# Conditioned transformer block: dilated attention, state-space mixer, gated merge, squared-ReLU MLP

A Trainium2 kernel in Tile, and a series of changes to it. Each change is traced through the code, then its result is given.

The kernel runs one conditioned block over 1024 prompt tokens and 8 sample tokens, in three column chunks of 384, 384 and 264. Dense layers split weights and activations into high and low float32r parts, and TensorE accumulates three products per 128-row slice into a 512-column PSUM tile that ScalarE or VectorE then evacuates. Python generators for attention, decode, the state-space scan and the norms are pumped between dense steps, and TensorE keeps the order in which the code issues its instructions. Tags with a fixed number of slots hold the weights, chunk tiles and intermediates in SBUF, and small DRAM tiles carry data between layouts. Tile adds the semaphore waits that order engines and DMAs over each tile.

## The inputs

The reference program's inputs, by name, type and shape:

~~~text
x_prompt: float32 [1, 1024, 1024]
x_sample: float32 [8, 1, 1024]
cache_kv_g0: float32 [1, 8, 128, 2, 4, 64]
cache_kv_g1: float32 [1, 8, 512, 2, 4, 64]
cache_kv_g2: float32 [1, 8, 2048, 2, 4, 64]
state_ssm: float32 [1, 8, 32, 64, 128]
state_conv: float32 [1, 8, 3, 4096]
c_prompt: float32 [1, 1024]
c_sample: float32 [8, 1024]
rel_bias: float32 [32, 12]
w_ada: float32 [1, 1024, 6144]
b_ada: float32 [1, 6144]
norm1_g: float32 [1, 1024]
norm2_g: float32 [1, 1024]
w_in: float32 [1, 1024, 10528]
conv_w: float32 [1, 4, 4096]
conv_b: float32 [1, 4096]
dt_bias: float32 [1, 32]
a_log: float32 [1, 32]
d_skip: float32 [1, 32]
ssd_norm_g: float32 [1, 2048]
w_o_attn: float32 [1, 256, 1024]
w_o_ssd: float32 [1, 2048, 1024]
w_out: float32 [1, 1024, 1024]
w_up: float32 [1, 1024, 4096]
w_down: float32 [1, 4096, 1024]
final_g: float32 [1024]
~~~

## The kernel

This version passes the check below. Parts that the changes do not touch are left out, as marked.

~~~python
import math
from contextlib import ExitStack
import concourse.bass as bass
import concourse.tile as tile
from concourse import mybir
F32 = mybir.dt.float32
F32R = mybir.dt.float32r
I32 = mybir.dt.int32
AF = mybir.ActivationFunctionType
OP = mybir.AluOpType
AX = mybir.AxisListType
PSUM = bass.MemoryType.PSUM
DRAM = bass.MemoryType.DRAM
D = 1024
S = 1024
NB = 8
NT = S + NB
CH = [(0, 384), (384, 384), (768, 264)]
GROUPS = [(128, 1), (512, 4), (2048, 16)]
EPS = 1e-6
CKB = (19, 10)
Q_C, K_C, V_C, Z_C, X_C, B_C, C_C, DT_C, GA_C, GS_C = (
    0, 768, 1536, 2304, 4352, 6400, 7424, 8448, 8480, 9504)
R_BADA, R_N1, R_N2, R_CB, R_SG = 0, 48, 56, 64, 96
def dap(src, offset, ap):
    return bass.AP(tensor=src.tensor, offset=src.offset + offset, ap=ap)
def trunk(tc, I, O):
    nc = tc.nc
    ctx = ExitStack()
    with ctx:
        _trunk(ctx, tc, nc, I, O)
def _trunk(ctx, tc, nc, I, O):
    V, A, P, T = nc.vector, nc.scalar, nc.gpsimd, nc.tensor
    dma = nc.sync.dma_start
    ctx.enter_context(tc.manual_schedule(engines={mybir.EngineType.PE}))
    consts = ctx.enter_context(tc.tile_pool(name="consts", bufs=1))
    dram = ctx.enter_context(tc.tile_pool(name="dram", bufs=1, space=DRAM))
    psum = ctx.enter_context(tc.tile_pool(name="psum", bufs=1, space=PSUM))
    wp = ctx.enter_context(tc.tile_pool(name="wp", bufs=1))
    hp_ = ctx.enter_context(tc.tile_pool(name="hp", bufs=1))
    def ps_mm():
        return psum.tile([128, 512], F32, name="mm", tag="mm", bufs=3)
    def ps_():
        return psum.tile([128, 512], F32, name="ps", tag="ps", bufs=5)
    def h_tiles(halo=0):
        return tuple([[hp_.tile([128, nt + (halo if ci else 0)], F32R, name=p, tag=f"{p}{ci}", bufs=8)
                       for ci, (_, nt) in enumerate(CH)] for _ in range(8)] for p in ('hh', 'hl'))
    def chs(t):
        return [t[:, t0:t0 + nt] for t0, nt in CH]
# ... lines 50 to 54 left out
    def load_raw(src, r0, kt, c0, n, pool=None, bufs=None):
        if not pool:
            raws.append(raws.pop(0))
            pool, bufs = raws[-1]
        raw = pool.tile([128, 512], F32, name="wraw", tag="wraw", bufs=bufs)
        raw = raw[:, :kt * n].rearrange("p (a b) -> p a b", a=kt)
        cols = src.shape[1]
        lastw[0] = dma(raw, dap(src, r0 * cols + c0, [[cols, 128], [128 * cols, kt], [1, n]]))
        return raw
    def load_w(src, r0, kt, c0, n, side=False, into=None, raw=None):
# ... lines 65 to 68 left out
        elif side:
            hi = wp.tile([128, 256], F32R, name="shi", tag="shi", bufs=2)
            lo = wp.tile([128, 256], F32R, name="slo", tag="slo", bufs=2)
        else:
            hi = wp.tile([128, 512], F32R, name="whi", tag="whi", bufs=4)
            lo = wp.tile([128, 512], F32R, name="wlo", tag="wlo", bufs=4)
# ... lines 75 to 78 left out
    class Dense:
        def __init__(self, src, r0, c0, n, x, evac, pre=None, halo=0):
            self.a = (src, r0, c0, n, x, evac, pre)
            self.halo = halo
            self.units = self.raw = None
        def fetch(self, kt=4):
            if self.raw is None:
                src, r0, c0, n, x, *_ = self.a
                nk = self.nk = len(x[0]) if isinstance(x, tuple) else 8
                self.kt = kt
                self.raw = [load_raw(src, r0 + 128 * k, min(kt, nk - k), c0, n) for k in range(0, nk, kt)]
        def load(self, into=None, kt=4):
            if self.units is None:
                self.fetch(kt)
                src, r0, c0, n, *_ = self.a
                self.units = [None] * self.nk
                for i, raw in enumerate(self.raw):
                    k = i * self.kt
                    u = min(self.kt, self.nk - k)
                    hi, lo = load_w(src, 0, u, c0, n, into=into[i] if into else None, raw=raw)
                    self.units[k:k + u] = [(hi[:, i, :], lo[:, i, :]) for i in range(u)]
        def steps(self):
            src, r0, c0, n, x, evac, pre = self.a
            if pre:
                pre()
            xh, xl = x if isinstance(x, tuple) else x()
            nk = len(xh)
            for ci, (t0, nt) in enumerate(CH):
                idle = 0
                while gated[0] and live[ci // 2] >= CKB[ci // 2] - 1 and idle < 20:
                    clock[0] += 1
                    idle = 0 if pump(2) else idle + 1
                ps = ps_mm()
                m = nt + (self.halo if ci else 0)
                for k in range(nk):
                    wh, wl = self.units[k]
                    a, b = xh[k][ci], xl[k][ci]
                    T.matmul(ps[:n, :m], wh, a, start=(k == 0), stop=False)
                    T.matmul(ps[:n, :m], wh, b, start=False, stop=False)
                    T.matmul(ps[:n, :m], wl, a, start=False, stop=(k == nk - 1))
                evac(ci, t0, nt, ps)
                yield
# ... lines 121 to 124 left out
    def rest(n):
        t = clock[0] + n
        while clock[0] < t:
            yield 'wait'
    def pump(n):
        done = 0
        while n > 0:
            for g in list(sides):
                r = next(g, 'end')
                if r == 'end':
                    sides.remove(g)
                if r != 'wait':
                    break
            else:
                return done
            n -= 1
            done += 1
        return done
    def drain():
        while sides:
            clock[0] += 1
            pump(2)
    nxt = []
    def run(jobs, pace=0.0, after=None, ahead=1):
        credit = 0.0
        jobs = list(jobs)
        for i, job in enumerate(jobs):
            job.load()
            if i + 1 < len(jobs):
                jobs[i + 1].load()
            elif after is not None:
                after.load()
            for j in jobs[i + 2:i + 1 + ahead]:
                j.fetch()
            for _ in job.steps():
                clock[0] += 1
                credit += pace
                k = int(credit)
                credit -= k
                pump(k)
    cst = consts.tile([128, 257], F32, name="cst")
    dma(cst, I['c_masks'])
    ident, tri, ones = cst[:, :128], cst[:, 128:256], cst[:, 256:]
    vecT = consts.tile([128, 112], F32, name="vecT")
    cwT = consts.tile([128, 4, 32], F32, name="cwT")
    mod = consts.tile([128, 48, 9], F32, name="mod")
    cT = consts.tile([128, 8, 9], F32, name="cT")
    A1 = consts.tile([128, 8, 9], F32, name="A1")
    dtk = consts.tile([128, 9, 32], F32, name="dtk")
    acs = consts.tile([128, 8, 32], F32, name="acs")
    dcy = consts.tile([128, 8, 32], F32, name="dcy")
    cdk = consts.tile([128, 8, 32], F32, name="cdk")
    dsel = consts.tile([128, 16, 17], F32, name="dsel")
    att_d = dram.tile([3, 2, NT, 132], F32, name="att_d")
    xT_d = dram.tile([8, 128, NT], F32, name="xT_d")
    rep_d = dram.tile([12, 128, 384], F32, name="rep_d")
    qkv_d = dram.tile([3, 8, 768], F32, name="qkv_d")
    bc_d = dram.tile([8, 2, 8, 128], F32, name="bc_d")
    ac_d = dram.tile([2, 32, 1024], F32, name="ac_d")
    HALO = 4
    hx_ = h_tiles(HALO)
    hh, hl = hx_
    h_ = tuple([[t[:, HALO if ci else 0:] for ci, t in enumerate(r)] for r in x] for x in hx_)
    def rsqrt_cols(y, v, t):
        V.tensor_scalar(y.bitcast(I32), v.bitcast(I32), -0.5, 1597463007.0, op0=OP.mult, op1=OP.add)
        for _ in range(3):
            V.tensor_tensor(t, v, y, op=OP.mult)
            V.scalar_tensor_tensor(t, t, -0.5, y, op0=OP.mult, op1=OP.mult)
            V.scalar_tensor_tensor(y, t, 1.5, y, op0=OP.add, op1=OP.mult)
    class Mod:
        def __init__(self, q, pool, bufs):
            self.q, self.pool, self.bufs = q, pool, bufs
            self.r = {}
        def raw(self, k):
            if k < 8:
                r = self.r[k] = self.pool.tile([128, 2048], F32, name="wada", tag="wada", bufs=self.bufs)
                lastw[0] = dma(r, dap(w_ada, 128 * k * 6 * D + 2048 * self.q, [[6 * D, 128], [1, 2048]]))
        def steps(self, slow=False):
            m = self.pool.tile([128, 512], F32, name="m4", tag="m4", bufs=1)
            for k in range(self.bufs):
                self.raw(k)
            if slow:
                yield from rest(2)
            ps = ps_() if slow else ps_mm()
            V.memset(ps, 0.0)
            if not slow:
                yield
            for k in range(8):
                for j in range(4):
                    T.matmul(ps[32 * j:32 * j + 9, :], cT[:, k, :], self.r[k][:, 512 * j:512 * (j + 1)],
                             start=(k == 0), stop=(k == 7))
                self.raw(k + self.bufs)
                if slow:
                    yield from rest(2)
                else:
                    yield
            V.tensor_copy(m[:, :256], ps[:, :256])
            A.copy(m[:, 256:], ps[:, 256:])
            if slow:
                yield from rest(1)
            pt = ps_()
            for i in range(4):
                T.transpose(pt[:, i * 128:(i + 1) * 128], m[:, i * 128:(i + 1) * 128], ident)
            f0 = 16 * self.q
            V.tensor_tensor(mod[:, f0:f0 + 16, :].rearrange("p (j i) c -> p j i c", i=4),
                            pt.rearrange("p (i j c) -> p j i c", i=4, j=4)[:, :, :, :9],
                            vecT[:, R_BADA + f0:R_BADA + f0 + 16].rearrange("p (j i) -> p j i", i=4)[:, :, :, None]
                            .to_broadcast([128, 4, 4, 9]), op=OP.add)
            yield
    def rstd_cols(sq, scale, eps, pool):
        ps = ps_()
        for i in range(3):
            T.matmul(ps[:, i:i + 1], sq[:, i * 128:(i + 1) * 128], ones, start=True, stop=True)
        r = pool.tile([128, 3, 3], F32, name="rstd", tag="rstd", bufs=2)
        V.tensor_scalar(r[:, 1], ps[:, :3], scale, eps, op0=OP.mult, op1=OP.add)
        rsqrt_cols(r[:, 0], r[:, 1], r[:, 2])
        return r[:, 0]
    qk_cm = [tc.tile_pool(name="qka", bufs=1), tc.tile_pool(name="qkb", bufs=1, side="right")]
    qk = [qk_cm[0].__enter__(), None]
    dr_cm = tc.tile_pool(name="dr", bufs=1)
    dr = dr_cm.__enter__()
    dtraw = dr.tile([32, NT], F32, name="dtraw")
    def dt_evac(ci, t0, nt, ps):
        V.tensor_copy(dtraw[:, t0:t0 + nt], ps[:32, :nt])
    dj = Dense(w_in, 0, DT_C, 32, h_, dt_evac)
    p0_cm = tc.tile_pool(name="p0", bufs=1)
    p0 = p0_cm.__enter__()
    px_cm = tc.tile_pool(name="px", bufs=1)
    px = px_cm.__enter__()
    WADA = 3
    def xt_tile():
        return px.tile([128, 1024], F32, name="xt", tag="xt", bufs=5)
    def xT_tile(dt=F32):
        return px.tile([128, 768 if dt == F32 else 1024], dt, name="xT", tag="xT", bufs=4)
# ... lines 259 to 262 left out
    def load_x(ci):
        for j in range(3 * ci, 3 * ci + 3):
            x = xt_tile()
            if j < 8:
                dma(x, I['x_prompt'][0, j * 128:(j + 1) * 128, :])
            else:
                dma(x[:8], I['x_sample'].rearrange("b o d -> (b o) d"))
            xt.append(x)
    mod0 = Mod(0, p0, WADA).steps()
    v12 = xT_tile()
    v1, v2 = v12[:112, :128], v12[:, 128:256]
    dma(v1[0:48], I['b_ada'].rearrange("o (a b) -> (o a) b", b=128))
    dma(v1[48:56], I['norm1_g'].rearrange("o (a b) -> (o a) b", b=128))
    dma(v1[56:64], I['norm2_g'].rearrange("o (a b) -> (o a) b", b=128))
    dma(v1[64:96], I['conv_b'].rearrange("o (a b) -> (o a) b", b=128))
    dma(v1[96:112], I['ssd_norm_g'].rearrange("o (a b) -> (o a) b", b=128))
    dma(v2, I['conv_w'].rearrange("o k (a b) -> (o k a) b", b=128))
    ss = p0.tile([128, 9], F32, name="ss")
    V.memset(ss, 1.0)
    rs = p0.tile([128, 2, 9], F32, name="rs")
    load_x(0)
    next(mod0)
    th = xt_tile()[:9]
    A.activation(th, c9, AF.Tanh, scale=0.5)
    V.scalar_tensor_tensor(c9, th, 1.0, c9, op0=OP.add, op1=OP.mult)
    ps = ps_()
# ... lines 289 to 291 left out
    ps = ps_()
    T.transpose(ps[:, :112], v1, ident[:112, :112])
    T.transpose(ps[:, 128:256], v2, ident)
    V.tensor_copy(vecT, ps[:, :112])
    A.mul(cwT, ps[:, 128:256].rearrange("p (k f) -> p k f", k=4), 0.5)
    A.mul(vecT[:, R_CB:R_CB + 32], vecT[:, R_CB:R_CB + 32], 0.5)
    xn = {}
    def make_x(ci):
        js = range(3 * ci, 3 * ci + 3)
        t0, nt = CH[ci]
        for j in js:
            n = 128 if j < 8 else 8
            junk = xT_tile(mybir.dt.bfloat16)
            A.activation(junk[:n], xt[j][:n], AF.Square, accum_out=ss[:n, j:j + 1])
        c3 = slice(3 * ci, 3 * ci + 3)
        V.tensor_scalar(ss[:, c3], ss[:, c3], 1.0 / D, EPS, op0=OP.mult, op1=OP.add)
        rsqrt_cols(rs[:, 0, c3], ss[:, c3], rs[:, 1, c3])
        st = {}
        for k in range(8):
            if k % 2 == 0:
                st[k] = st[k + 1] = xT_tile().rearrange("p (k t) -> p k t", k=2)
            ps = ps_()
            for i, j in enumerate(js):
                n = 128 if j < 8 else 8
                T.transpose(ps[:, i * 128:i * 128 + n], xt[j][:n, k * 128:(k + 1) * 128], ident[:n, :n])
            A.copy(st[k][:, k % 2, :nt], ps[:, :nt])
        yield
        rb = ps_()
        for i, j in enumerate(js):
            T.transpose(rb[:, i * 128:(i + 1) * 128], rs[:, 0, j:j + 1].to_broadcast([128, 128]), ident)
        for k in range(8):
            x = xn[k, ci] = p0.tile([128, nt], F32, name="xn", tag=f"xn{ci}", bufs=8)
            V.tensor_tensor(x, st[k][:, k % 2, :nt], rb[:, :nt], op=OP.mult)
        yield
        for k in range(0, 8, 2):
            dma(xT_d[k:k + 2, :, t0:t0 + nt].rearrange("k p t -> p k t"), st[k][:, :, :nt])
        yield
    def make_h(ci):
        t0, nt = CH[ci]
        n = min(S, t0 + nt) - t0
        for k in range(8):
            x = xn[k, ci]
            if k % 2:
                A.activation(x[:, :n], x[:, :n], AF.Identity, bias=mod[:, k, 0:1], scale=A1[:, k, 0:1])
            else:
                V.tensor_scalar(x[:, :n], x[:, :n], A1[:, k, 0:1], mod[:, k, 0:1], op0=OP.mult, op1=OP.add)
            if nt > n:
                V.tensor_tensor(x[:, n:nt], x[:, n:nt], A1[:, k, 1:9], op=OP.mult)
                V.tensor_tensor(x[:, n:nt], x[:, n:nt], mod[:, k, 1:9], op=OP.add)
            A.copy(h_[0][k][ci], x)
            V.tensor_tensor(h_[1][k][ci], x, h_[0][k][ci], op=OP.subtract)
            if ci:
                for y, z in zip(hx_, h_):
                    A.copy(y[k][ci][:, :HALO], z[k][ci - 1][:, CH[ci - 1][1] - HALO:])
    mx = [make_x(ci) for ci in range(3)]
    next(mx[0])
    next(mod0)
    next(mx[0])
    for _ in range(7):
        next(mod0)
    ckp = None
    def ck(n=384, count=0, dt=F32):
        k = int(n <= 264)
        live[k] += count
        return ckp.tile([128, (384, 264)[k]], dt, name="ck", tag=f"ck{k}", bufs=CKB[k])
    def abig():
        return at.tile([128, NT], F32, name="big", tag="big", bufs=12)
    def bias_side():
        relb = dp.tile([33, 12], F32, name="relb")
        V.memset(relb, -1e30)
        dma(relb[:32], I['rel_bias'])
        ohs = []
        for g in range(3):
            ohs.append(dp.tile([33, 384], F32, name="oh", tag="oh", bufs=2))
            dma(ohs[g], I['c_onehot'][:, g, :])
        yield from rest(2)
        for g in range(3):
            oh = ohs[g]
            for h in range(4 * g, 4 * g + 4):
                ps = ps_()
                T.matmul(ps[:, :384], relb[:, h:h + 1].to_broadcast([33, 128]), oh, start=True, stop=True)
                st = dp.tile([128, 384], F32, name="rep", tag="oh2", bufs=2)
                V.tensor_copy(st, ps[:, :384])
                dma(rep_d[h], st)
                repped.add(h)
                if h % 2:
                    yield from rest(1)
    def attn_jobs(u, tiles):
        g, t = divmod(u, 2)
        dil = GROUPS[g][1]
        jobs = []
        for w, c in enumerate((Q_C, K_C, V_C)):
            def pre():
                while u > 1 and ats[u - 2] in sides:
                    clock[0] += 1
                    pump(2)
                tiles.append(qk[u % 2].tile([128, NT], F32, name="big", tag="big", bufs=3))
            def evac(ci, t0, nt, ps, w=w):
                dst = tiles[w]
                n = min(S, t0 + nt) - t0
                i0 = t0 // dil
                o = dst[:, :S].rearrange("p (r i) -> p i r", r=dil)[:, i0:i0 + n // dil, :]
                i = ps[:, :n].rearrange("p (i r) -> p i r", r=dil)
                if w == 0:
                    A.mul(o, i, 0.125)
                elif w == 1:
                    A.copy(o, i)
                else:
                    V.tensor_copy(o, i)
                if nt > n:
                    if w == 0:
                        V.tensor_scalar(dst[:, S:], ps[:, n:nt], 0.125, None, op0=OP.mult)
                    else:
                        V.tensor_copy(dst[:, S:], ps[:, n:nt])
                    if w == 2:
                        tiles.append('made')
            jobs.append(Dense(w_in, 0, c + g * 256 + t * 128, 128, h_, evac, pre=pre))
        return jobs
    def attn_side(u, tiles):
# ... lines 411 to 417 left out
        bias = at.tile([128, 2, 256], F32, name="bias", tag="bias", bufs=2)
# ... lines 419 to 431 left out
        def tok(j):
            kout = j == 7 if g == 0 else (j % 2 == 1 if g == 1 else True)
            kv = vtok[j] = at.tile([128, 2, 128], F32, name="kv", tag="kv", bufs=5)
# ... lines 435 to 449 left out
        def scores(j):
            nk = 128 * len(kbs[j])
            b0 = 128 if (g < 2 and nk == 128) else 0
            st = sts[j] = at.tile([128, 2, 256], F32, name="st", tag="st", bufs=4)
            o = os_[j] = at.tile([128, 132], F32, name="o", tag="o", bufs=4)
            lm = o[:, 128:132]
            nm = at.tile([128, 2], F32, name="nm", tag="nm", bufs=2)
# ... lines 457 to 468 left out
        def turn(j):
            ps = ps_()
            n = len(kbs[j])
            for kb in range(n):
                for hb in range(2):
                    i = 2 * kb + hb
                    T.transpose(ps[:, i * 128:(i + 1) * 128], sts[j][:, hb, kb * 128:(kb + 1) * 128], ident)
            pt = pts[j] = at.tile([128, 4, 128], F32, name="pt", tag="pt", bufs=2)
            (A.copy if j % 2 else V.tensor_copy)(pt.rearrange("p a b -> p (a b)")[:, :256 * n], ps[:, :256 * n])
# ... lines 478 to 497 left out
        for j in range(11):
# ... lines 499 to 502 left out
            if j == 0:
                row = at.tile([8, 3, 128], F32, name="row", tag="row", bufs=1)
# ... lines 505 to 518 left out
    def decode_attn(g):
# ... lines 520 to 525 left out
        row = dc.tile([8, 3, 256], F32, name="row", tag="row", bufs=1)
        dma(row.rearrange("p k c -> p (k c)"), qkv_d[g])
        bd = dc.tile([8, 4, 129], F32, name="bd", tag="bd", bufs=1)
        dma(bd, dap(rep_d, g * 4 * 128 * 384 + 127, [[384, 8], [128 * 384, 4], [1, 129]]))
        sc = dc.tile([128, 4, 8], F32, name="sc", tag="sc", bufs=1)
        for b in range(8):
            qb = dc.tile([128, 256], F32, name="qb", tag="qb", bufs=2)
            dma(qb, dap(qkv_d, (g * 8 + b) * 768, [[0, 128], [1, 256]]))
            kc = dc.tile([128, 256], F32, name="kc", tag="kc", bufs=4)
# ... lines 535 to 540 left out
        sm = dc.tile([8, 4, 129], F32, name="sm", tag="sm", bufs=1)
        so_ = dc.tile([8, 2, 132], F32, name="so_", tag="so_", bufs=1)
        tm = dc.tile([8, 4, 64], F32, name="tm", tag="tm", bufs=1)
        tv = tm.rearrange("p h d -> p (h d)")
        sn = dc.tile([8, 8], F32, name="sn", tag="sn", bufs=1)
# ... lines 546 to 552 left out
        mx = dc.tile([8, 4], F32, name="mx8", tag="mx8", bufs=1)
        V.tensor_reduce(mx, sm, axis=AX.X, op=OP.max)
        V.tensor_copy(so_[:, :, 130:132], mx.rearrange("p (t h) -> p t h", t=2))
        V.tensor_scalar(sn[:, 4:8], mx, -1.0, None, op0=OP.mult)
        for h in range(4):
            A.activation(sm[:, h, :], sm[:, h, :], AF.Exp, bias=sn[:, 4 + h:5 + h],
                         accum_out=so_[:, h // 2, 128 + h % 2:129 + h % 2])
        yield from rest(3)
        ps = ps_()
        for h in range(4):
            T.transpose(ps[:, h * 8:(h + 1) * 8], sm[:, h, :128], ident[:8, :8])
        pd = dc.tile([128, 8, 4], F32, name="pd", tag="pd", bufs=1)
        V.tensor_copy(pd, ps[:, :32].rearrange("p (h b) -> p b h", h=4))
        yield from rest(1)
        pu = ps_()
        vcs = {}
        def fetch(b):
            if b < 8:
                vcs[b] = dc.tile([128, 256], F32, name="vc", tag="kc", bufs=4)
                dma(vcs[b], dap(cache, b * off * 512 + 256, [[dil * 512, 128], [1, 256]]))
        for b in range(3):
            fetch(b)
        for b in range(8):
            if b % 2 == 0:
                yield from rest(1)
            fetch(b + 3)
            for t in range(2):
                T.matmul(pu[:, t * 32 + b * 4:t * 32 + b * 4 + 4], vcs[b][:, t * 128:(t + 1) * 128],
                         pd[:, b, :], start=True, stop=True)
        uT = dc.tile([128, 2, 8], F32, name="uT", tag="uT", bufs=1)
        puv = pu[:, :64].rearrange("p (t b h) -> p t b h", t=2, h=4)
        for t in range(2):
            for hb in range(2):
                V.tensor_copy(uT[hb * 64:(hb + 1) * 64, t, :],
                              puv[hb * 64:(hb + 1) * 64, t, :, 2 * t + hb])
        yield from rest(1)
        ps = ps_()
        for t in range(2):
            T.transpose(ps[:8, t * 128:(t + 1) * 128], uT[:, t, :], ident)
        V.tensor_tensor(tm, row[:, 2, :].rearrange("p (h d) -> p h d", h=4),
                        sm[:, :, 128:129].to_broadcast([8, 4, 64]), op=OP.mult)
        V.tensor_tensor(so_[:, :, :128], ps[:8, :256].rearrange("p (t c) -> p t c", t=2),
                        tv.rearrange("p (t c) -> p t c", t=2), op=OP.add)
        dma(att_d[g, :, S:, :].rearrange("t b c -> b t c"), so_)
        yield
    def dt_side(dp):
        raw = dtraw
        sel = dp.tile([32, 144], F32, name="sel")
        dma(sel, I['c_sel'])
        bdt = dp.tile([128, 2, 32], F32, name="bdt")
        dma(bdt[:, 0, :], dap(I['dt_bias'], 0, [[0, 128], [1, 32]]))
        dma(bdt[:, 1, :], dap(I['a_log'], 0, [[0, 128], [1, 32]]))
        r17 = dp.tile([32, 17], F32, name="r17")
# ... lines 606 to 611 left out
        x = dp.tile([128, 9, 32], F32, name="x")
# ... lines 613 to 616 left out
        u = dp.tile([128, 9, 32], F32, name="u")
        t = dp.tile([128, 9, 32], F32, name="t")
        t2 = dp.tile([128, 9, 32], F32, name="t2")
        p = dp.tile([128, 9, 32], F32, name="p")
# ... lines 621 to 647 left out
        es = dp.tile([8, 32], F32, name="es")
        A.activation(es, a[:8, 8, :], AF.Exp)
        yield from rest(1)
        for i in range(2):
            ar = dp.tile([32, 2, 512], F32, name="ar", tag="ar", bufs=1)
# ... lines 653 to 662 left out
        r16 = dp.tile([32, 16, 17], F32, name="r16")
# ... lines 664 to 675 left out
    def acc_tiles():
        return [accp.tile([128, NT], F32, name="acc", tag="acc", bufs=8) for _ in range(8)]
    def z_jobs(gi, tl):
        jobs = []
        for t in range(2):
            tl['z'].append([None] * 3)
            def evac(ci, t0, nt, ps, t=t):
                dst = tl['z'][t][ci] = ck(nt, 1)
                th = sa.tile([128, 384], F32, name="th", tag="th", bufs=2)
                A.activation(th[:, :nt], ps[:, :nt], AF.Tanh, scale=0.5)
                V.scalar_tensor_tensor(dst[:, :nt], th[:, :nt], 1.0, ps[:, :nt], op0=OP.add, op1=OP.mult)
                tl['nz'] += 1
            jobs.append(Dense(w_in, 0, Z_C + gi * 256 + t * 128, 128, h_, evac))
        return jobs
    def x_jobs(gi, tl):
        chans = [gi * 256, gi * 256 + 128, 2048 + gi * 128, 3072 + gi * 128]
        st = {}
        def fin():
            pt = ps_()
            for i in range(4):
                T.transpose(pt[:11, i * 128:(i + 1) * 128], st['last'][:, i, :], ident)
            for p, parts in enumerate((((chans[0], 0, 256),), ((chans[2], 0, 128), (chans[3], 128, 128)))):
                t = sa.tile([11, 256], F32, name="tail", tag="tail", bufs=2)
                A.copy(t, pt[:11, p * 256:(p + 1) * 256])
                for lo, o, n in parts:
                    dma(cpr[:, lo:lo + n], t[0:3, o:o + n])
                    dma(dap(O['conv_sample'], 2 * 4096 + lo, [[3 * 4096, 8], [1, n]]), t[3:11, o:o + n])
        tl['fin'] = fin
        jobs = []
        for i, ch in enumerate(chans):
            f = ch // 128
            tl['x'].append([None] * 3)
            def evac(ci, t0, nt, ps, i=i, f=f):
# ... lines 709 to 719 left out
                if nt > n:
                    V.scalar_tensor_tensor(acc[:, n:nt], ps[:, x0 + n:x0 + nt], w[3], cvs[:, f, :],
                                           op0=OP.mult, op1=OP.add)
                    if i == 0:
                        st['last'] = sa.tile([128, 4, 11], F32, name="last", tag="last", bufs=2)
                    A.copy(st['last'][:, i, :], ps[:, x0 + n - 3:x0 + nt])
                th = sa.tile([128, 384], F32, name="th", tag="th", bufs=2)
# ... lines 727 to 733 left out
    def ssd_sides(gi, tl):
        X, Z = tl['x'], tl['z']
        hs = slice(4 * gi, 4 * gi + 4)
        def at_(i, c):
            return X[i][c // 3][:, (c % 3) * 128:(c % 3) * 128 + 128]
        sam = slice(256, 264)
        def decode():
# ... lines 741 to 745 left out
            rb = sa.tile([11, 256], F32, name="rb", tag="tail", bufs=2)[:8].rearrange("p (k n) -> p k n", k=2)
# ... lines 747 to 752 left out
            def load(bh):
                if bh > 3:
                    return
                bc = sd.tile([128, 2, 2, 128], F32, name="bc", tag="bc", bufs=2)
                dma(bc, dap(bc_d, gi * 2048 + bh * 256, [[0, 128], [1024, 2], [128, 2], [1, 128]]))
                hs_ = []
                for t in range(2):
                    r0 = bh * 2 * 262144 + (4 * gi + 2 * t) * 8192
                    hst = sd.tile([128, 2, 128], F32, name="hst", tag="hst", bufs=3)
                    dma(hst, dap(ws, r0, [[128, 128], [262144, 2], [1, 128]]))
                    hs_.append((r0, hst))
                got[bh] = bc, hs_
            load(0)
            yield from rest(2)
            for bh in range(4):
                load(bh + 1)
                bc, hs_ = got[bh]
                for t, (r0, hst) in enumerate(hs_):
                    ds = dsel[:, 2 * gi + t, :]
                    dx = sd.tile([128, 8], F32, name="dx", tag="dx", bufs=2)
                    xcol = X[t][2][:, 256 + 2 * bh:258 + 2 * bh]
                    V.tensor_tensor(dx[:, :2], xcol, ds[:, 2 * bh:2 * bh + 2], op=OP.mult)
                    for i in range(2):
                        tmp = sd.tile([128, 128], F32, name="tmp", tag="tmp", bufs=3)
# ... lines 777 to 785 left out
        A_, S_ = {}, {}
        D_ = {}
        def load(c):
            if c > 7:
                return
            ar = D_[c] = sd.tile([128, 4, 128], F32, name="ar", tag="ar", bufs=3)
            dma(ar, dap(ac_d, 4 * gi * 1024 + c * 128, [[0, 128], [1024, 4], [1, 128]]))
        def prep(c):
            ar = D_.pop(c)
            er = None
            if c:
                er = sd.tile([128, 2, 128], F32, name="er", tag="er", bufs=2)
# ... lines 798 to 805 left out
            xd = sd.tile([128, 4, 64], F32, name="xd", tag="xd", bufs=2)
            xw = sd.tile([128, 4, 64], F32, name="xw", tag="xw", bufs=2)
            bt = sd.tile([128, 128], F32, name="bt", tag="bt", bufs=2)
            cb = sd.tile([128, 128], F32, name="cb", tag="cb", bufs=1)
# ... lines 810 to 821 left out
        def state(c):
# ... lines 823 to 825 left out
            st = S_[c] = sd.tile([128, 256], F32, name="state", tag="state", bufs=3)
# ... lines 827 to 833 left out
        def out(c):
# ... lines 835 to 848 left out
            for t in range(2):
                V.scalar_tensor_tensor(at_(t, c), at_(t, c), dsel[:, 2 * gi + t, 16:17],
                                       er[:, t, :] if c else py[:, t * 128:(t + 1) * 128],
                                       op0=OP.mult, op1=OP.add)
        sq_, rs_, hi_, lo_ = {}, {}, {}, {}
        def sums(ci):
            nt = CH[ci][1]
            sq = sq_[ci] = [sd.tile([128, 384], F32, name="sq", tag="sq", bufs=2) for _ in range(2)]
            for t in range(2):
                P.tensor_tensor(X[t][ci][:, :nt], X[t][ci][:, :nt], Z[t][ci][:, :nt], op=OP.mult)
                A.activation(sq[t][:, :nt], X[t][ci][:, :nt], AF.Square)
            V.tensor_tensor(sq[0][:, :nt], sq[0][:, :nt], sq[1][:, :nt], op=OP.add)
            if nt < 384:
                V.memset(sq[0][:, nt:], 0.0)
        def rstd(ci):
            rs_[ci] = rstd_cols(sq_[ci][0], 1.0 / 256, 4 * EPS, sd)
        def norm(ci):
            nt = CH[ci][1]
            ps = ps_()
            for i in range(3):
                T.transpose(ps[:, i * 128:(i + 1) * 128], rs_[ci][:, i:i + 1].to_broadcast([128, 128]), ident)
            for t in range(2):
                y = X[t][ci][:, :nt]
                V.scalar_tensor_tensor(y, y, vecT[:, R_SG + 2 * gi + t:R_SG + 2 * gi + t + 1],
                                       ps[:, :nt], op0=OP.mult, op1=OP.mult)
                hi_[t, ci] = ck(nt, dt=F32R)[:, :nt]
                lo_[t, ci] = ck(nt, dt=F32R)[:, :nt]
                A.copy(hi_[t, ci], y)
                P.tensor_tensor(lo_[t, ci], y, hi_[t, ci], op=OP.subtract)
        def project():
            w = {}
            def fetch(f):
                if f < 8:
                    w[f] = load_w(w_os, gi * 256, 2, f * 128, 128, side=True)
            fetch(0)
            yield from rest(1)
            for f in range(8):
                fetch(f + 1)
                hi, lo = w[f]
                for ci, (t0, nt) in enumerate(CH):
                    ps = ps_mm()
                    for t in range(2):
# ... lines 891 to 901 left out
        def chunks():
# ... lines 903 to 928 left out
            fin = sd.tile([128, 2, 128], F32, name="fin", tag="er", bufs=2)
# ... lines 930 to 932 left out
        def finish_():
            for ci in range(3):
# ... lines 935 to 938 left out
                yield from rest(2)
                rstd(ci)
                yield from rest(2)
                norm(ci)
                yield
            yield from project()
        return [finish_(), chunks(), decode()]
    def finish(gens):
        idle = 0
        while any(g in sides for g in gens):
            clock[0] += 1
            idle = 0 if pump(2) else idle + 1
            assert idle < 50
    tls = [dict(z=[], x=[], nz=0, nx=0, c=0, dec=0) for _ in range(8)]
    atl = [[] for _ in range(6)]
    aj = [attn_jobs(u, atl[u]) for u in range(6)]
    first = [dj] + aj[0]
    dj.load()
    aj[0][0].load()
    load_x(1)
    wt = [p0.tile([128, 2048], F32R, name="wada", tag="wada", bufs=WADA) for _ in range(2)]
    next(mod0)
    V.scalar_tensor_tensor(A1, mod[:, 8:16, :], 1.0, vecT[:, R_N1:R_N1 + 8, None].to_broadcast([128, 8, 9]),
                           op0=OP.add, op1=OP.mult)
    make_h(0)
    for j, w in zip(aj[0][1:], wt):
        j.load(into=[(w[:, i * 1024:i * 1024 + 512], w[:, i * 1024 + 512:i * 1024 + 1024]) for i in range(2)])
    next(mx[0])
    load_x(2)
    gens = [j.steps() for j in first]
    def first_(i):
        next(gens[i])
        clock[0] += 1
    first_(0)
    next(mx[1])
    first_(1)
    next(mx[1])
    make_h(1)
    first_(2)
    next(mx[1])
    next(mx[2])
    first_(3)
    next(mx[2])
    make_h(2)
    next(mx[2])
    px_cm.__exit__(None, None, None)
    for ci in range(1, 3):
        for i in range(4):
            first_(i)
    p0_cm.__exit__(None, None, None)
    at_cm = tc.tile_pool(name="at", bufs=1, side="right")
    at = at_cm.__enter__()
    dc_cm = tc.tile_pool(name="dc", bufs=1, side="right")
    dc = dc_cm.__enter__()
    qk[1] = qk_cm[1].__enter__()
    dp_cm = tc.tile_pool(name="dt", bufs=1)
    dp = dp_cm.__enter__()
    dts = dt_side(dp)
    mods = (x for q in (1, 2) for x in Mod(q, dp, 2).steps(True))
    sides.extend([dts, bias_side(), mods])
    ats = [attn_side(u, atl[u]) for u in range(6)]
    sides.extend(ats)
    sides.append(x for g in range(3) for x in decode_attn(g))
    run([x for u in range(1, 6) for x in aj[u]], pace=4.0)
    finish([dts, mods])
    dp_cm.__exit__(None, None, None)
    dr_cm.__exit__(None, None, None)
    finish(ats[:5])
    qk_cm[0].__exit__(None, None, None)
    ck_cm = tc.tile_pool(name="ck", bufs=1)
    ckp = ck_cm.__enter__()
    sa_cm = tc.tile_pool(name="sa", bufs=1)
    sa = sa_cm.__enter__()
    cvs = sa.tile([128, 32, 8], F32, name="cvs")
    def conv_side():
# ... lines 1014 to 1021 left out
        for f0 in (0, 16):
# ... lines 1023 to 1029 left out
            c, t = (sa.tile([128, 384], F32, name="th", tag="th", bufs=2)[:, :128]
# ... lines 1031 to 1047 left out
    sd_cm = tc.tile_pool(name="sd", bufs=1)
    sd = sd_cm.__enter__()
    accp = ctx.enter_context(tc.tile_pool(name="accp", bufs=1, side="right"))
# ... lines 1051 to 1061 left out
    def ga_job(f):
        def ev(ci, t0, nt, ps):
            t = tas[f, ci] = ck(nt, 1)
            A.activation(t[:, :nt], ps[:, :nt], AF.Tanh, scale=0.5)
        return Dense(w_in, 0, GA_C + f * 128, 128, h_, ev)
    def gs_job(f):
        def ev(ci, t0, nt, ps):
            t = ck(nt)
            A.activation(t[:, :nt], ps[:, :nt], AF.Tanh, scale=0.5)
            s = sacc[f][:, t0:t0 + nt]
            V.scalar_tensor_tensor(s, t[:, :nt], 1.0, s, op0=OP.add, op1=OP.mult)
        return Dense(w_in, 0, GS_C + f * 128, 128, h_, ev)
# ... lines 1074 to 1079 left out
    mg_cm = tc.tile_pool(name="mg", bufs=1)
# ... lines 1081 to 1085 left out
    ath = [mg.tile([128, NT], F32R, name=f"ath{t}") for t in range(2)]
    atlo = [mg.tile([128, NT], F32R, name=f"atl{t}") for t in range(2)]
    at2 = tuple([chs(t) for t in x] for x in (ath, atlo))
    def merge():
        ms = {}
        def load(j):
            n = 128 if j < 8 else 8
            m = ms[j] = mg.tile([128, 3, 2, 132], F32, name="m", tag="m", bufs=3)
            dma(m[:n].rearrange("p g t c -> p (g t) c"),
                dap(att_d, j * 128 * 132, [[132, n], [NT * 132, 6], [1, 132]]))
        def weigh(j):
            n = 128 if j < 8 else 8
            m = ms[j]
            mx = mg.tile([128, 2, 2], F32, name="mx", tag="mx", bufs=2)
            e = mg.tile([128, 3, 2, 2], F32, name="e", tag="e", bufs=2)
            w = mg.tile([128, 3, 2, 2], F32, name="w", tag="w", bufs=2)
# ... lines 1102 to 1133 left out
    def oa_job(f):
        def ev(ci, t0, nt, ps):
            t = tas[f, ci][:, :nt]
            s = sacc[f][:, t0:t0 + nt]
            V.scalar_tensor_tensor(t, t, 1.0, ps[:, :nt], op0=OP.add, op1=OP.mult)
            P.tensor_tensor(s, s, t, op=OP.add)
            A.copy(g_[0][f][ci], s)
            V.tensor_tensor(g_[1][f][ci], s, g_[0][f][ci], op=OP.subtract)
            if ci == 2:
                oa_done.append(f)
        return Dense(w_oa, 0, f * 128, 128, at2, ev)
    def add_gated(x, t0, nt, ps, gate):
        n = min(S, t0 + nt) - t0
        V.scalar_tensor_tensor(x[:, t0:t0 + n], ps[:, :n], gate[:, 0:1], x[:, t0:t0 + n],
                               op0=OP.mult, op1=OP.add)
        if nt > n:
            tm = consts.tile([128, 8], F32, name="gtmp", tag="gtmp", bufs=2)
            V.tensor_tensor(tm, ps[:, n:nt], gate[:, 1:9], op=OP.mult)
            V.tensor_tensor(x[:, S:], x[:, S:], tm, op=OP.add)
# ... lines 1153 to 1164 left out
    def xT_side():
        for f in range(8):
            while len(oa_done) <= f:
                yield 'wait'
            yield from rest(1)
            dma(x1[f], xT_d[f])
            yield
# ... lines 1172 to 1179 left out
    wo = [wo_job(f) for f in range(8)]
    sides.append(xT_side())
    run(oa, pace=0.7, after=wo[0])
    drain()
    n2_cm = tc.tile_pool(name="n2", bufs=1, side="right")
    n2 = n2_cm.__enter__()
    ssq = [n2.tile([128, 384], F32, name=f"ssq{i}") for i in range(3)]
    wo_n = [0, 0, 0]
    def norm2(ci):
        t0, nt = CH[ci]
        sl = slice(t0, t0 + nt)
        n = min(S, t0 + nt) - t0
        while wo_n[ci] < 8:
            yield 'wait'
        if nt < 384:
            V.memset(ssq[ci][:, nt:], 0.0)
        yield from rest(1)
        r = rstd_cols(ssq[ci], 1.0 / D, EPS, n2)
        yield from rest(1)
        ps = ps_()
        for i in range(3):
            T.transpose(ps[:, i * 128:(i + 1) * 128], r[:, i:i + 1].to_broadcast([128, 128]), ident)
        for f in range(8):
            t = n2.tile([128, 384], F32, name="ht", tag="ht", bufs=3)
            V.tensor_tensor(t[:, :nt], x1[f][:, sl], ps[:, :nt], op=OP.mult)
            A.activation(t[:, :n], t[:, :n], AF.Identity, bias=mod[:, 24 + f, 0:1], scale=A2[:, f, 0:1])
            if nt > n:
                V.tensor_tensor(t[:, n:nt], t[:, n:nt], A2[:, f, 1:9], op=OP.mult)
                V.tensor_tensor(t[:, n:nt], t[:, n:nt], mod[:, 24 + f, 1:9], op=OP.add)
            (A.copy if f % 2 else V.tensor_copy)(uh[f][ci], t[:, :nt])
            (V if f % 2 else P).tensor_tensor(ul[f][ci], t[:, :nt], uh[f][ci], op=OP.subtract)
        yield
    def run_by_chunk(jobs, pace, after=()):
        gens = [j.steps() for j in jobs]
        after = list(after)
        for ci in range(3):
            for i, g in enumerate(gens):
                next(g)
                if ci and after:
                    after.pop(0).load()
                clock[0] += 1
                pump(pace)
    def up_job(f, x, i):
        def ev(ci, t0, nt, ps):
            dh, dl = x[0][i], x[1][i]
            sl = slice(t0, t0 + nt)
            r = ml.tile([128, 384], F32, name="r", tag="r", bufs=3)
            A.activation(r[:, :nt], ps[:, :nt], AF.Relu)
            V.tensor_tensor(r[:, :nt], r[:, :nt], r[:, :nt], op=OP.mult)
            A.copy(dh[:, sl], r[:, :nt])
            V.tensor_tensor(dl[:, sl], r[:, :nt], dh[:, sl], op=OP.subtract)
        return Dense(w_up, 0, f * 128, 128, lambda: u_, ev)
# ... lines 1232 to 1250 left out
    ml_cm = tc.tile_pool(name="ml", bufs=1)
# ... lines 1252 to 1268 left out
    def down_job(blk, f, x):
        def ev(ci, t0, nt, ps):
            add_gated(x1[f], t0, nt, ps, mod[:, 40 + f, :])
        return Dense(w_dn, blk * 512, f * 128, 128, x, ev)
    for blk in range(8):
        x = xs[blk]
        for i, n in enumerate(("dh", "dl")):
            x[i].extend(ml.tile([128, NT], F32R, name=n, tag=n, bufs=6) for _ in range(4))
# ... lines 1277 to 1285 left out
    with tc.tile_pool(name="fn", bufs=1) as fn:
        fgb = ml.tile([128, NT], F32R, name="dh", tag="dh", bufs=6).bitcast(F32)[:, :1024]
        jk = ml.tile([128, NT], F32R, name="dl", tag="dl", bufs=6).bitcast(F32)
# ... lines 1289 to 1291 left out
        def out_rows(j):
            n = 128 if j < 8 else 8
            return n, slice(j * 128, j * 128 + n)
        def turn(j, f0, f1, ps=None, c0=0):
            n, sl = out_rows(j)
            if j not in rows:
                rows[j] = fn.tile([128, 1024], F32, name="xo", tag="xo", bufs=3)
# ... lines 1299 to 1302 left out
            def evac(acc):
                w = (f1 - f0) * 128
                A.activation(jk[:n, :w], ps[:n, c0:c0 + w], AF.Square, accum_out=acc[:n])
                V.tensor_tensor(rows[j][:n, f0 * 128:f1 * 128], ps[:n, c0:c0 + w],
                                fgb[:n, f0 * 128:f1 * 128], op=OP.mult)
            return evac
        def put(j, r):
            n, sl = out_rows(j)
            o = O['y_prompt'][0, sl, :] if j < 8 else O['y_sample'].rearrange("b o d -> (b o) d")
            if j == 7:
                A.mul(rows[j][:n], rows[j][:n], r[:n])
            else:
                V.tensor_scalar(rows[j][:n], rows[j][:n], r[:n], None, op0=OP.mult)
            dma(o, rows[j][:n])
        def final(ci):
            s2 = fn.tile([128, 6, 3], F32, name="s2", tag="s2", bufs=2)
# ... lines 1319 to 1386 left out
_INS = ['x_prompt', 'x_sample', 'cache_kv_g0', 'cache_kv_g1', 'cache_kv_g2', 'state_ssm', 'state_conv',
# ... lines 1388 to 1390 left out
_OUTS = {
# ... lines 1392 to 1399 left out
def kernel(**inputs):
# ... lines 1401 to 1406 left out
    I = {n: nc.dram_tensor(n, a.shape, mybir.dt.from_np(a.dtype), kind="ExternalInput").ap()
         for n, a in arrays.items()}
    O = {n: nc.dram_tensor(n, s, F32, kind="ExternalOutput").ap() for n, s in _OUTS.items()}
# ... lines 1410 to 1414 left out
~~~

## The check

Each version is built for the chip and then run in the instruction-level simulator with its race detector on. The run must end, and the outputs must be finite and agree with the reference within bounds. A version can fail by a data race (a PSUM bank conflict among them), a semaphore race, a deadlock, NaN or inf, wrong values, a read of memory that it has not written, or a refusal by the build. The simulator fills memory that was never written with NaN and refuses most reads of bytes that still belong to an earlier tile. Tile gives a tile its slot at its first write; tiles of one tag take their slots in the order in which the code first writes them, while other ready work may be reordered; a deadlock over slots is found when the kernel is built.

## Change 1, to the kernel above

This one passes the check and is taken as given; a later change starts from it.

~~~diff
--- before.py
+++ after.py
@@ -331,10 +331,7 @@
         n = min(S, t0 + nt) - t0
         for k in range(8):
             x = xn[k, ci]
-            if k % 2:
-                A.activation(x[:, :n], x[:, :n], AF.Identity, bias=mod[:, k, 0:1], scale=A1[:, k, 0:1])
-            else:
-                V.tensor_scalar(x[:, :n], x[:, :n], A1[:, k, 0:1], mod[:, k, 0:1], op0=OP.mult, op1=OP.add)
+            V.tensor_scalar(x[:, :n], x[:, :n], A1[:, k, 0:1], mod[:, k, 0:1], op0=OP.mult, op1=OP.add)
             if nt > n:
                 V.tensor_tensor(x[:, n:nt], x[:, n:nt], A1[:, k, 1:9], op=OP.mult)
                 V.tensor_tensor(x[:, n:nt], x[:, n:nt], mod[:, k, 1:9], op=OP.add)
~~~

## Change 2, on top of change 1

~~~diff
--- before.py
+++ after.py
@@ -201,14 +201,12 @@
                 lastw[0] = dma(r, dap(w_ada, 128 * k * 6 * D + 2048 * self.q, [[6 * D, 128], [1, 2048]]))
         def steps(self, slow=False):
             m = self.pool.tile([128, 512], F32, name="m4", tag="m4", bufs=1)
+            P.memset(m, 0.0)
             for k in range(self.bufs):
                 self.raw(k)
             if slow:
                 yield from rest(2)
             ps = ps_() if slow else ps_mm()
-            V.memset(ps, 0.0)
-            if not slow:
-                yield
             for k in range(8):
                 for j in range(4):
                     T.matmul(ps[32 * j:32 * j + 9, :], cT[:, k, :], self.r[k][:, 512 * j:512 * (j + 1)],
@@ -268,20 +266,19 @@
             else:
                 dma(x[:8], I['x_sample'].rearrange("b o d -> (b o) d"))
             xt.append(x)
-    mod0 = Mod(0, p0, WADA).steps()
-    v12 = xT_tile()
-    v1, v2 = v12[:112, :128], v12[:, 128:256]
+    mod0 = Mod(0, p0, 3).steps()
+    v1 = px.tile([112, 128], F32, name="v1")
     dma(v1[0:48], I['b_ada'].rearrange("o (a b) -> (o a) b", b=128))
     dma(v1[48:56], I['norm1_g'].rearrange("o (a b) -> (o a) b", b=128))
     dma(v1[56:64], I['norm2_g'].rearrange("o (a b) -> (o a) b", b=128))
     dma(v1[64:96], I['conv_b'].rearrange("o (a b) -> (o a) b", b=128))
     dma(v1[96:112], I['ssd_norm_g'].rearrange("o (a b) -> (o a) b", b=128))
+    v2 = px.tile([128, 128], F32, name="v2")
     dma(v2, I['conv_w'].rearrange("o k (a b) -> (o k a) b", b=128))
     ss = p0.tile([128, 9], F32, name="ss")
     V.memset(ss, 1.0)
     rs = p0.tile([128, 2, 9], F32, name="rs")
     load_x(0)
-    next(mod0)
     th = xt_tile()[:9]
     A.activation(th, c9, AF.Tanh, scale=0.5)
     V.scalar_tensor_tensor(c9, th, 1.0, c9, op0=OP.add, op1=OP.mult)
@@ -301,7 +298,7 @@
         t0, nt = CH[ci]
         for j in js:
             n = 128 if j < 8 else 8
-            junk = xT_tile(mybir.dt.bfloat16)
+            junk = px.tile([128, 1024], mybir.dt.bfloat16, name="junk", tag="junk", bufs=1)
             A.activation(junk[:n], xt[j][:n], AF.Square, accum_out=ss[:n, j:j + 1])
         c3 = slice(3 * ci, 3 * ci + 3)
         V.tensor_scalar(ss[:, c3], ss[:, c3], 1.0 / D, EPS, op0=OP.mult, op1=OP.add)
@@ -309,23 +306,20 @@
         st = {}
         for k in range(8):
             if k % 2 == 0:
-                st[k] = st[k + 1] = xT_tile().rearrange("p (k t) -> p k t", k=2)
+                st[k] = st[k + 1] = px.tile([128, 2, 384], F32, name="xT", tag="xT", bufs=3)
             ps = ps_()
             for i, j in enumerate(js):
                 n = 128 if j < 8 else 8
                 T.transpose(ps[:, i * 128:i * 128 + n], xt[j][:n, k * 128:(k + 1) * 128], ident[:n, :n])
             A.copy(st[k][:, k % 2, :nt], ps[:, :nt])
-        yield
-        rb = ps_()
-        for i, j in enumerate(js):
-            T.transpose(rb[:, i * 128:(i + 1) * 128], rs[:, 0, j:j + 1].to_broadcast([128, 128]), ident)
-        for k in range(8):
+            if k == 0:
+                rb = ps_()
+                for i, j in enumerate(js):
+                    T.transpose(rb[:, i * 128:(i + 1) * 128], rs[:, 0, j:j + 1].to_broadcast([128, 128]), ident)
             x = xn[k, ci] = p0.tile([128, nt], F32, name="xn", tag=f"xn{ci}", bufs=8)
             V.tensor_tensor(x, st[k][:, k % 2, :nt], rb[:, :nt], op=OP.mult)
-        yield
-        for k in range(0, 8, 2):
-            dma(xT_d[k:k + 2, :, t0:t0 + nt].rearrange("k p t -> p k t"), st[k][:, :, :nt])
-        yield
+            if k % 2:
+                dma(xT_d[k - 1:k + 1, :, t0:t0 + nt].rearrange("k p t -> p k t"), st[k][:, :, :nt])
     def make_h(ci):
         t0, nt = CH[ci]
         n = min(S, t0 + nt) - t0
@@ -340,12 +334,12 @@
             if ci:
                 for y, z in zip(hx_, h_):
                     A.copy(y[k][ci][:, :HALO], z[k][ci - 1][:, CH[ci - 1][1] - HALO:])
-    mx = [make_x(ci) for ci in range(3)]
-    next(mx[0])
-    next(mod0)
-    next(mx[0])
-    for _ in range(7):
-        next(mod0)
+    make_x(0)
+    for _ in mod0:
+        pass
+    V.tensor_scalar(A1, mod[:, 8:16, :], 1.0, None, op0=OP.add)
+    V.tensor_tensor(A1, A1, vecT[:, R_N1:R_N1 + 8, None].to_broadcast([128, 8, 9]), op=OP.mult)
+    make_h(0)
     ckp = None
     def ck(n=384, count=0, dt=F32):
         k = int(n <= 264)
@@ -950,38 +944,25 @@
     atl = [[] for _ in range(6)]
     aj = [attn_jobs(u, atl[u]) for u in range(6)]
     first = [dj] + aj[0]
-    dj.load()
+    wt = [p0.tile([128, 2048], F32R, name="wada", tag="wada", bufs=3) for _ in range(2)]
+    dj.load(into=[(wt[0][:, i * 256:i * 256 + 128], wt[0][:, i * 256 + 128:i * 256 + 256]) for i in range(2)])
     aj[0][0].load()
     load_x(1)
-    wt = [p0.tile([128, 2048], F32R, name="wada", tag="wada", bufs=WADA) for _ in range(2)]
-    next(mod0)
-    V.scalar_tensor_tensor(A1, mod[:, 8:16, :], 1.0, vecT[:, R_N1:R_N1 + 8, None].to_broadcast([128, 8, 9]),
-                           op0=OP.add, op1=OP.mult)
-    make_h(0)
-    for j, w in zip(aj[0][1:], wt):
-        j.load(into=[(w[:, i * 1024:i * 1024 + 512], w[:, i * 1024 + 512:i * 1024 + 1024]) for i in range(2)])
-    next(mx[0])
+    aj[0][1].load()
+    aj[0][2].load(into=[(wt[1][:, i * 1024:i * 1024 + 512], wt[1][:, i * 1024 + 512:i * 1024 + 1024])
+                        for i in range(2)])
     load_x(2)
     gens = [j.steps() for j in first]
-    def first_(i):
-        next(gens[i])
-        clock[0] += 1
-    first_(0)
-    next(mx[1])
-    first_(1)
-    next(mx[1])
-    make_h(1)
-    first_(2)
-    next(mx[1])
-    next(mx[2])
-    first_(3)
-    next(mx[2])
-    make_h(2)
-    next(mx[2])
-    px_cm.__exit__(None, None, None)
-    for ci in range(1, 3):
-        for i in range(4):
-            first_(i)
+    make_x(1)
+    for ci in range(3):
+        for i, g in enumerate(gens):
+            next(g)
+            clock[0] += 1
+            if i == 0 and ci < 2:
+                make_h(ci + 1)
+            if i == 1 and ci == 0:
+                make_x(2)
+                px_cm.__exit__(None, None, None)
     p0_cm.__exit__(None, None, None)
     at_cm = tc.tile_pool(name="at", bufs=1, side="right")
     at = at_cm.__enter__()
~~~

The change turns make_x into a plain function, runs Mod 0 straight through, clears m rather than ps, and rearranges the startup tiles and loads. Two things are to be checked: whether every element of ps copied into m has been written since ps took its slot, and whether the wt tiles get wada slots whose earlier readers come before them in issue order.

`cT[:, k, :]` has 9 columns, so each matmul writes `ps[32 * j:32 * j + 9, :]`. Over j = 0 to 3 that is partitions 0-8, 32-40, 64-72 and 96-104, which is 36 of 128. The eight k passes rewrite the same 36 rows. The removed `V.memset(ps, 0.0)` wrote the other 92; `P.memset(m, 0.0)` writes the SBUF tile `m` instead. `for _ in mod0:` then reaches `V.tensor_copy(m[:, :256], ps[:, :256])`, which reads all 128 partitions, and partitions 9-31 have no writer since `ps` took its slot.

`A.copy(m[:, 256:], ps[:, 256:])` has the same fault but follows on the same bank, and the slow path meets it later through `ps_()`. The slice `[:, :, :, :9]` discards the columns these rows become, so what is broken is the simulator's rule on unwritten memory, not the value meant for `mod`.

The `wt` tiles are the ninth and tenth of tag `wada`, with three slots. All readers of the eight earlier tiles are matmuls issued while `mod0` runs, before `dj.load(into=...)`, so that place holds.

Verdict: it reads memory that it has not written, or goes out of bounds.

Result: the version read memory that it had not written, or went out of bounds.

~~~text
RuntimeError: Attempt to read data for psum tensor mm_282 (id: 12) accessed memory that's partially uninitialized
~~~

## Change 3, to the kernel above

~~~diff
--- before.py
+++ after.py
@@ -177,6 +177,7 @@
     dsel = consts.tile([128, 16, 17], F32, name="dsel")
     att_d = dram.tile([3, 2, NT, 132], F32, name="att_d")
     xT_d = dram.tile([8, 128, NT], F32, name="xT_d")
+    rep1_d = dram.tile([12, 384], F32, name="rep1_d")
     rep_d = dram.tile([12, 128, 384], F32, name="rep_d")
     qkv_d = dram.tile([3, 8, 768], F32, name="qkv_d")
     bc_d = dram.tile([8, 2, 8, 128], F32, name="bc_d")
@@ -200,7 +201,6 @@
                 r = self.r[k] = self.pool.tile([128, 2048], F32, name="wada", tag="wada", bufs=self.bufs)
                 lastw[0] = dma(r, dap(w_ada, 128 * k * 6 * D + 2048 * self.q, [[6 * D, 128], [1, 2048]]))
         def steps(self, slow=False):
-            m = self.pool.tile([128, 512], F32, name="m4", tag="m4", bufs=1)
             for k in range(self.bufs):
                 self.raw(k)
             if slow:
@@ -218,6 +218,7 @@
                     yield from rest(2)
                 else:
                     yield
+            m = self.pool.tile([128, 512], F32, name="m4", tag="m4", bufs=1)
             V.tensor_copy(m[:, :256], ps[:, :256])
             A.copy(m[:, 256:], ps[:, 256:])
             if slow:
@@ -251,7 +252,7 @@
     p0 = p0_cm.__enter__()
     px_cm = tc.tile_pool(name="px", bufs=1)
     px = px_cm.__enter__()
-    WADA = 3
+    WADA = 4
     def xt_tile():
         return px.tile([128, 1024], F32, name="xt", tag="xt", bufs=5)
     def xT_tile(dt=F32):
@@ -319,8 +320,15 @@
         rb = ps_()
         for i, j in enumerate(js):
             T.transpose(rb[:, i * 128:(i + 1) * 128], rs[:, 0, j:j + 1].to_broadcast([128, 128]), ident)
+        if ci == 2:
+            last = (p0.tile([128, 2048], F32, name="wada", tag="wada", bufs=WADA),
+                    p0.tile([128, 512], F32, name="m4", tag="m4", bufs=1))
         for k in range(8):
-            x = xn[k, ci] = p0.tile([128, nt], F32, name="xn", tag=f"xn{ci}", bufs=8)
+            if ci < 2:
+                x = p0.tile([128, nt], F32, name="xn", tag=f"xn{ci}", bufs=8)
+            else:
+                x = last[k // 7][:, k % 7 * nt:(k % 7 + 1) * nt]
+            xn[k, ci] = x
             V.tensor_tensor(x, st[k][:, k % 2, :nt], rb[:, :nt], op=OP.mult)
         yield
         for k in range(0, 8, 2):
@@ -362,20 +370,18 @@
         dma(relb[:32], I['rel_bias'])
         ohs = []
         for g in range(3):
-            ohs.append(dp.tile([33, 384], F32, name="oh", tag="oh", bufs=2))
+            ohs.append(dp.tile([33, 384], F32, name="oh", tag="oh", bufs=3))
             dma(ohs[g], I['c_onehot'][:, g, :])
         yield from rest(2)
         for g in range(3):
-            oh = ohs[g]
-            for h in range(4 * g, 4 * g + 4):
-                ps = ps_()
-                T.matmul(ps[:, :384], relb[:, h:h + 1].to_broadcast([33, 128]), oh, start=True, stop=True)
-                st = dp.tile([128, 384], F32, name="rep", tag="oh2", bufs=2)
-                V.tensor_copy(st, ps[:, :384])
-                dma(rep_d[h], st)
-                repped.add(h)
-                if h % 2:
-                    yield from rest(1)
+            ps = ps_()
+            T.matmul(ps[:4, :384], relb[:, 4 * g:4 * g + 4], ohs[g], start=True, stop=True)
+            st = dp.tile([4, 384], F32, name="rep", tag="oh2", bufs=1)
+            V.tensor_copy(st, ps[:4, :384])
+            dma(rep1_d[4 * g:4 * g + 4], st)
+            dma(rep_d[4 * g:4 * g + 4], dap(rep1_d, 4 * g * 384, [[384, 4], [0, 128], [1, 384]]))
+            repped.update(range(4 * g, 4 * g + 4))
+            yield from rest(1)
     def attn_jobs(u, tiles):
         g, t = divmod(u, 2)
         dil = GROUPS[g][1]
@@ -564,34 +570,33 @@
         pd = dc.tile([128, 8, 4], F32, name="pd", tag="pd", bufs=1)
         V.tensor_copy(pd, ps[:, :32].rearrange("p (h b) -> p b h", h=4))
         yield from rest(1)
-        pu = ps_()
         vcs = {}
         def fetch(b):
-            if b < 8:
-                vcs[b] = dc.tile([128, 256], F32, name="vc", tag="kc", bufs=4)
-                dma(vcs[b], dap(cache, b * off * 512 + 256, [[dil * 512, 128], [1, 256]]))
-        for b in range(3):
+            vcs[b] = dc.tile([128, 256], F32, name="vc", tag="kc", bufs=4)
+            dma(vcs[b], dap(cache, b * off * 512 + 256, [[dil * 512, 128], [1, 256]]))
+        for b in range(4):
             fetch(b)
-        for b in range(8):
-            if b % 2 == 0:
-                yield from rest(1)
-            fetch(b + 3)
-            for t in range(2):
-                T.matmul(pu[:, t * 32 + b * 4:t * 32 + b * 4 + 4], vcs[b][:, t * 128:(t + 1) * 128],
-                         pd[:, b, :], start=True, stop=True)
-        uT = dc.tile([128, 2, 8], F32, name="uT", tag="uT", bufs=1)
-        puv = pu[:, :64].rearrange("p (t b h) -> p t b h", t=2, h=4)
-        for t in range(2):
-            for hb in range(2):
-                V.tensor_copy(uT[hb * 64:(hb + 1) * 64, t, :],
-                              puv[hb * 64:(hb + 1) * 64, t, :, 2 * t + hb])
         yield from rest(1)
-        ps = ps_()
-        for t in range(2):
-            T.transpose(ps[:8, t * 128:(t + 1) * 128], uT[:, t, :], ident)
+        pu = ps_()
+        V.memset(pu, 0.0)
+        for i in range(2):
+            for j in range(4):
+                T.matmul(pu[32 * j:32 * j + 4, 256 * i:256 * i + 256], pd[:, 4 * i + j, :], vcs[4 * i + j],
+                         start=True, stop=True)
+            if i == 0:
+                for b in range(4, 8):
+                    fetch(b)
+                yield from rest(2)
+        su = [dc.tile([128, 256], F32, name="su", tag="kc", bufs=4) for _ in range(2)]
+        for i in range(2):
+            (A.copy if i else V.tensor_copy)(su[i], pu[:, 256 * i:256 * i + 256])
+        u8 = dc.tile([8, 4, 64], F32, name="u8", tag="u8", bufs=1)
+        for i in range(2):
+            for h in range(4):
+                dma(u8[4 * i:4 * i + 4, h, :], su[i].rearrange("(j r) c -> j r c", r=32)[:, h, 64 * h:64 * h + 64])
         V.tensor_tensor(tm, row[:, 2, :].rearrange("p (h d) -> p h d", h=4),
                         sm[:, :, 128:129].to_broadcast([8, 4, 64]), op=OP.mult)
-        V.tensor_tensor(so_[:, :, :128], ps[:8, :256].rearrange("p (t c) -> p t c", t=2),
+        V.tensor_tensor(so_[:, :, :128], u8.rearrange("p (t h) d -> p t (h d)", t=2),
                         tv.rearrange("p (t c) -> p t c", t=2), op=OP.add)
         dma(att_d[g, :, S:, :].rearrange("t b c -> b t c"), so_)
         yield
@@ -976,15 +981,16 @@
     make_h(1)
     first_(2)
     next(mx[1])
+    first_(3)
+    first_(0)
     next(mx[2])
-    first_(3)
+    first_(1)
     next(mx[2])
     make_h(2)
     next(mx[2])
     px_cm.__exit__(None, None, None)
-    for ci in range(1, 3):
-        for i in range(4):
-            first_(i)
+    for i in (2, 3, 0, 1, 2, 3):
+        first_(i)
     p0_cm.__exit__(None, None, None)
     at_cm = tc.tile_pool(name="at", bufs=1, side="right")
     at = at_cm.__enter__()
~~~

The change broadcasts bias rows through rep1_d, regroups decode attention's value matmuls by quadrant, and stores the last xn chunk in wada and m4 slots. Two things are to be checked: whether each DMA into rep_d reads rep1_d only after its rows have landed, and whether u8 row 4*i+j receives head h from partition 32*j+h of su[i].

For group g the first DMA writes `rep1_d[4 * g:4 * g + 4]`, 1536 elements from 1536*g. The second reads `[[384, 4], [0, 128], [1, 384]]` from offset `4 * g * 384`: the same elements, each row repeated 128 times for a [4, 128, 384] destination. The Trainium skill's page "DMA: Bandwidth & Descriptors" says a shared queue does not order two DMAs, while the full completion semaphore does. `dap` keeps `src.tensor`, so Tile sees a read after a write and places that wait.

For b = 4*i+j, `pd[:, 4 * i + j, :]` holds 128 keys by 4 heads. Its matmul with `vcs[4 * i + j]` puts head h on partition 32*j+h, columns 256*i to 256*i+255. Each matmul is a complete group, and the i = 1 starts clear bits, not the data of columns 0-255. `V.memset(pu, 0.0)` covers the remaining rows, so both `su` copies read written memory. Indexing `su[i].rearrange("(j r) c -> j r c", r=32)` at r = h leaves dim 0 stepping 32 partitions from h. Entry j is partition 32*j+h and lands in row 4*i+j, with head h's columns 64*h to 64*h+63.

Verdict: it passes the check.

Result: the version passed the check.

## Change 4, on top of change 3

~~~diff
--- before.py
+++ after.py
@@ -164,6 +164,8 @@
                 pump(k)
     cst = consts.tile([128, 257], F32, name="cst")
     dma(cst, I['c_masks'])
+    mhalf = consts.tile([128, 1], F32, name="mhalf")
+    V.memset(mhalf, -0.5)
     ident, tri, ones = cst[:, :128], cst[:, 128:256], cst[:, 256:]
     vecT = consts.tile([128, 112], F32, name="vecT")
     cwT = consts.tile([128, 4, 32], F32, name="cwT")
@@ -187,11 +189,11 @@
     hh, hl = hx_
     h_ = tuple([[t[:, HALO if ci else 0:] for ci, t in enumerate(r)] for r in x] for x in hx_)
     def rsqrt_cols(y, v, t):
-        V.tensor_scalar(y.bitcast(I32), v.bitcast(I32), -0.5, 1597463007.0, op0=OP.mult, op1=OP.add)
-        for _ in range(3):
-            V.tensor_tensor(t, v, y, op=OP.mult)
-            V.scalar_tensor_tensor(t, t, -0.5, y, op0=OP.mult, op1=OP.mult)
-            V.scalar_tensor_tensor(y, t, 1.5, y, op0=OP.add, op1=OP.mult)
+        V.memset(t, -0.5)
+        P.tensor_tensor(y, v, t, op=OP.pow)
+        V.tensor_tensor(t, v, y, op=OP.mult)
+        V.scalar_tensor_tensor(t, t, -0.5, y, op0=OP.mult, op1=OP.mult)
+        V.scalar_tensor_tensor(y, t, 1.5, y, op0=OP.add, op1=OP.mult)
     class Mod:
         def __init__(self, q, pool, bufs):
             self.q, self.pool, self.bufs = q, pool, bufs
@@ -232,14 +234,22 @@
                             vecT[:, R_BADA + f0:R_BADA + f0 + 16].rearrange("p (j i) -> p j i", i=4)[:, :, :, None]
                             .to_broadcast([128, 4, 4, 9]), op=OP.add)
             yield
-    def rstd_cols(sq, scale, eps, pool):
+    def rstd_rows(sq, scale, eps, t):
         ps = ps_()
         for i in range(3):
-            T.matmul(ps[:, i:i + 1], sq[:, i * 128:(i + 1) * 128], ones, start=True, stop=True)
-        r = pool.tile([128, 3, 3], F32, name="rstd", tag="rstd", bufs=2)
-        V.tensor_scalar(r[:, 1], ps[:, :3], scale, eps, op0=OP.mult, op1=OP.add)
+            T.matmul(ps[32 * i:32 * i + 32, :128], ones.to_broadcast([128, 32]), sq[:, i * 128:(i + 1) * 128],
+                     start=True, stop=True)
+        r = t[:96, :384].rearrange("p (k c) -> p k c", k=3)
+        V.tensor_scalar(r[:, 1], ps[:96, :128], scale, eps, op0=OP.mult, op1=OP.add)
         rsqrt_cols(r[:, 0], r[:, 1], r[:, 2])
         return r[:, 0]
+    def spread_rows(r):
+        ps = ps_()
+        for i in range(3):
+            T.matmul(ps[:, i * 128:(i + 1) * 128],
+                     ident[32 * i:32 * i + 32, 32 * i:32 * i + 1].to_broadcast([32, 128]),
+                     r[32 * i:32 * i + 32], start=True, stop=True)
+        return ps
     qk_cm = [tc.tile_pool(name="qka", bufs=1), tc.tile_pool(name="qkb", bufs=1, side="right")]
     qk = [qk_cm[0].__enter__(), None]
     dr_cm = tc.tile_pool(name="dr", bufs=1)
@@ -866,12 +876,10 @@
             if nt < 384:
                 V.memset(sq[0][:, nt:], 0.0)
         def rstd(ci):
-            rs_[ci] = rstd_cols(sq_[ci][0], 1.0 / 256, 4 * EPS, sd)
+            rs_[ci] = rstd_rows(sq_[ci][0], 1.0 / 256, 4 * EPS, sq_[ci][1])
         def norm(ci):
             nt = CH[ci][1]
-            ps = ps_()
-            for i in range(3):
-                T.transpose(ps[:, i * 128:(i + 1) * 128], rs_[ci][:, i:i + 1].to_broadcast([128, 128]), ident)
+            ps = spread_rows(rs_[ci])
             for t in range(2):
                 y = X[t][ci][:, :nt]
                 V.scalar_tensor_tensor(y, y, vecT[:, R_SG + 2 * gi + t:R_SG + 2 * gi + t + 1],
@@ -1200,11 +1208,9 @@
         if nt < 384:
             V.memset(ssq[ci][:, nt:], 0.0)
         yield from rest(1)
-        r = rstd_cols(ssq[ci], 1.0 / D, EPS, n2)
+        r = rstd_rows(ssq[ci], 1.0 / D, EPS, n2.tile([128, 384], F32, name="rstd", tag="ht", bufs=3))
         yield from rest(1)
-        ps = ps_()
-        for i in range(3):
-            T.transpose(ps[:, i * 128:(i + 1) * 128], r[:, i:i + 1].to_broadcast([128, 128]), ident)
+        ps = spread_rows(r)
         for f in range(8):
             t = n2.tile([128, 384], F32, name="ht", tag="ht", bufs=3)
             V.tensor_tensor(t[:, :nt], x1[f][:, sl], ps[:, :nt], op=OP.mult)
~~~

The change computes the reciprocal square root with a GpSimd power and one refinement, and keeps the norm statistics as rows that spread_rows broadcasts by matmul. Two things are to be checked: whether rows kept in sq_[ci][1] or an ht tile stay intact until spread_rows reads them, and whether spread_rows' three 32-row matmuls each deliver their own row to all 128 partitions of ps.

`rstd_rows` keeps result, argument and scratch as three 128-column groups of `t[:96, :384]`. In `rstd(ci)` that is `sq_[ci][1]`, which `sums` has already added into `sq_[ci][0]`. In `norm2` it is an `ht` tile first written before the eight later ones. A slot is released only after all accessors of its tile, so the next owner's first write waits for the reads in `spread_rows`. The rows stay intact.

`ident[32 * i:32 * i + 32, 32 * i:32 * i + 1]` is 1 in its first row and 0 in the other 31, so the arithmetic selects row 32*i. The stationary operands, however, start at partitions 0, 32 and 64 with 32 rows each: three different row tiles of the array. All write partitions 0-127 of `ps`, at columns 0-127, 128-255 and 256-383, and 512 F32 columns are one 2 KiB bank.

The loop issues them back to back with no wait between. The Trainium skill's page "PSUM — Partial Sum Buffer" forbids different row tiles one bank and quadrant at once, disjoint columns included. In `norm(ci)`, the matmul for i = 1 collides with i = 0.

Verdict: it fails with a data race.

Result: the version failed with a data race.

~~~text
PsumBankConflict: PSUM bank conflict (core 0): PE WRITE(ps_5916) and the earlier PE WRITE(ps_5916) both use PSUM bank 7, partitions 0-31, and nothing orders them: the earlier instruction is PE instruction #2812 and engine PE is only synchronized with PE instructions through #2750. PSUM collision: two Tensor Engine matmuls from different row tiles (stationary operands at SBUF partitions 0 and 32, tiling mode 32x128) write the same PSUM bank quadrant (partitions 0-127 and 0-127) without ordering. The PE array runs different row tiles of one tiling mode concurrently; on trn2 this is NRT error 1004 (PSUM_COLLISION) at 4 or more fp32 columns per matmul and silently wrong sums at 1-2 columns. Order the two with a semaphore wait, or put them on different banks. (neuron-cc's scheduler fences such pairs, in a pass concourse does not run; Tile serializes the accesses to each PSUM bank.)
[cut]
~~~
